# A change to a kernel

A Trainium2 kernel in raw Bass. Each change is traced through the code before it is run; then its result is given, and at the end why.

## The inputs

From the reference program:

~~~python
D_MODEL = 1024
BATCH = 1
SEQ = 256
DEPTH = 1
DEC_BATCH = 1
DEC_SEQ = 512
PAST_LEN = 128
HEAD_DIM = 64
N_ATTN_HEADS = 8
ATTN_WIDTH = N_ATTN_HEADS * HEAD_DIM
HYENA_WIDTH = D_MODEL - ATTN_WIDTH
HYENA_ORDER = 2
SHORT_CONV = 3
FILTER_EMB = 33
FILTER_BANDS = (FILTER_EMB - 1) // 2
FILTER_HIDDEN = 64
FAST_DECAY_PCT = 0.3
SLOW_DECAY_PCT = 1.5
DECAY_TARGET = 1e-2
DILATED_PATTERNS = ((128, 1), (512, 4), (2048, 16))
N_EXPERTS = 16
EC_CAPACITY = 2
D_EXPERT = 2816
NORM_EPS = 1e-6
MASK_VALUE = -1e30
IN_WIDTH = 3 * ATTN_WIDTH + 3 * HYENA_WIDTH
kernel_name = 'hymba_longnet_hyena_ec_encoder'
_drawn_inputs = setup_inputs
def setup_inputs(seed: int = 0) -> dict:
    key = jax.random.key(seed)
    ks = jax.random.split(key, 24)
    nrm = lambda k, shape, scale: jax.random.normal(k, shape, jnp.float32) * scale
    gain = lambda k, shape: 1.0 + 0.02 * jax.random.normal(k, shape, jnp.float32)
    return {
        'x_prompt': nrm(ks[0], (BATCH, SEQ, D_MODEL), 1.0),
        'x_sample': nrm(ks[1], (DEC_BATCH, DEC_SEQ, D_MODEL), 1.0),
        'norm_mix_g': gain(ks[2], (DEPTH, D_MODEL)),
        'w_in': nrm(ks[3], (DEPTH, D_MODEL, IN_WIDTH), D_MODEL ** -0.5),
        'short_w': nrm(ks[4], (DEPTH, SHORT_CONV, 3 * HYENA_WIDTH), SHORT_CONV ** -0.5),
        'short_b': nrm(ks[5], (DEPTH, 3 * HYENA_WIDTH), 0.02),
        'filt_w1': nrm(ks[6], (DEPTH, FILTER_EMB, FILTER_HIDDEN), FILTER_EMB ** -0.5),
        'filt_b1': nrm(ks[7], (DEPTH, FILTER_HIDDEN), 0.1),
        'filt_w2': nrm(ks[8], (DEPTH, FILTER_HIDDEN, FILTER_HIDDEN), FILTER_HIDDEN ** -0.5),
        'filt_b2': nrm(ks[9], (DEPTH, FILTER_HIDDEN), 0.1),
        'filt_w3': nrm(ks[10], (DEPTH, FILTER_HIDDEN, FILTER_HIDDEN), FILTER_HIDDEN ** -0.5),
        'filt_b3': nrm(ks[11], (DEPTH, FILTER_HIDDEN), 0.1),
        'filt_w4': nrm(ks[12], (DEPTH, FILTER_HIDDEN, HYENA_ORDER * 2 * HYENA_WIDTH), 0.1 * FILTER_HIDDEN ** -0.5),
        'filt_freq': gain(ks[13], (DEPTH, FILTER_HIDDEN)),
        'hyena_skip': nrm(ks[14], (DEPTH, HYENA_ORDER, HYENA_WIDTH), 1.0),
        'attn_out_g': gain(ks[15], (DEPTH, ATTN_WIDTH)),
        'hyena_out_g': gain(ks[16], (DEPTH, HYENA_WIDTH)),
        'w_out': nrm(ks[17], (DEPTH, D_MODEL, D_MODEL), D_MODEL ** -0.5),
        'norm_ffn_g': gain(ks[18], (DEPTH, D_MODEL)),
        'w_router': nrm(ks[19], (DEPTH, D_MODEL, N_EXPERTS), D_MODEL ** -0.5),
        'w_gate': nrm(ks[20], (DEPTH, N_EXPERTS, D_MODEL, D_EXPERT), D_MODEL ** -0.5),
        'w_up': nrm(ks[21], (DEPTH, N_EXPERTS, D_MODEL, D_EXPERT), D_MODEL ** -0.5),
        'w_down': nrm(ks[22], (DEPTH, N_EXPERTS, D_EXPERT, D_MODEL), D_EXPERT ** -0.5),
        'final_g': gain(ks[23], (D_MODEL,)),
    }
def setup_inputs(seed=0):
    import zlib
    import numpy as np
    out = dict(_drawn_inputs(seed))
    spreads = {}
    factors = {'filt_freq': 6.315,
     'attn_out_g': 4.315,
     'hyena_out_g': 4.484,
     'norm_ffn_g': 4.434,
     'final_g': 2.902}
    for name, (base, spread) in spreads.items():
        noise = np.random.default_rng([zlib.crc32(name.encode()), seed]).standard_normal(out[name].shape)
        drawn = base * np.exp(spread * noise) if base else spread * noise
        out[name] = jnp.asarray(drawn.astype(out[name].dtype))
    for name, factor in factors.items():
        out[name] = (out[name] * factor).astype(out[name].dtype)
    return out
~~~

## The kernel

This version passes the check below. Parts that the changes do not touch are left out, as marked.

~~~python
import math
from contextlib import ExitStack
import numpy as np
import concourse.bass as bass
from concourse import mybir
F32 = mybir.dt.float32
F32R = mybir.dt.float32r
BF16 = mybir.dt.bfloat16
U32 = mybir.dt.uint32
ALU = mybir.AluOpType
ACT = mybir.ActivationFunctionType
AX = mybir.AxisListType
P = 128
D = 1024
KD = D // P
W = 512
HEADS, DH = 8, 64
L_PROMPT, L_SAMPLE = 256, 512
TOKENS = L_PROMPT + L_SAMPLE
TILES = TOKENS // P
# ... lines 21 to 24 left out
EPS = 1e-6
FILTER_EMB, FILTER_HID, ORDER = 33, 64, 2
EXPERTS, FF = 16, 2816
CAP_SAMPLE, CAP_PROMPT = 2 * L_SAMPLE // EXPERTS, 2 * L_PROMPT // EXPERTS
SLOTS = CAP_SAMPLE + CAP_PROMPT
BIAS_OFF = L_SAMPLE - P
BIAS_W = L_SAMPLE + BIAS_OFF
WIDTHS = (512, 512, 512, 512, 512, 256)
CHUNKS = len(WIDTHS)
PARTS = [w // 256 for w in WIDTHS]
UNITS_PER_EXPERT = 3 * sum(PARTS)
UNIT_W = 2048
LEAD = 2 * PARTS[0]
W_RAW = 4
EXTRA = 3
RAW_RING, SPLIT_RING = 11, 3
FIRST_EXTRA = RAW_RING + SPLIT_RING
ALL_UNITS = EXPERTS * UNITS_PER_EXPERT
# ... lines 43 to 48 left out
def chunk_step(c):
    after = (c + 1) % CHUNKS
# ... lines 51 to 71 left out
def encoder(nc, t, out_prompt, out_sample):
    xn_dram = nc.dram_tensor("xn_rows", [TOKENS, D], F32).ap()
    y_dram = nc.dram_tensor("y_rows", [TOKENS, D], F32).ap()
    with ExitStack() as ctx:
        def sem(name):
            return ctx.enter_context(nc.semaphore(name))
        def region(name, kb, size_kb, dt=F32):
            return nc.alloc_sbuf_tensor_at(name, [P, int(size_kb * KB)], dt, offset=SBUF_BASE + int(kb * 1024))
        xreg = region("xreg", 0, 24)
# ... lines 81 to 84 left out
        breg = region("breg", 104, 96)
# ... lines 86 to 90 left out
        at = [200 * 1024]
        def sb(name, shape):
            size = 4 * int(np.prod(shape[1:]))
            tensor = nc.alloc_sbuf_tensor_at(name, shape, F32, offset=SBUF_BASE + at[0])
            at[0] += -(-size // 32) * 32
# ... lines 96 to 105 stand in the diff
        wrt = sb("wrt", [P, KD, EXPERTS])
        convw = sb("convw", [P, 4, 12])
        def view(reg, kb, shape, parts=P, dt=None):
            n = int(np.prod(shape))
            start = int(kb * KB)
            v = reg[0:parts, start:start + n]
            names = "abcd"[:len(shape)]
            if len(shape) == 1:
                return v
            return v.rearrange("p (" + " ".join(names) + ") -> p " + " ".join(names),
                               **{c: s for c, s in zip(names[:-1], shape[:-1])})
        x = view(xreg, 0, (TILES, D))
        x_early = view(breg, 36, (TILES, D))
        hT_prompt = view(hreg, 16, (KD, L_PROMPT))
        hT_sample = [reg[:, :].rearrange("p (k t) -> p k t", k=KD) for reg in h_split]
        w_raw = [view(wreg, 4 * s, (KD, P)) for s in range(W_RAW)]
        w_parts = [[w_in_split[:, (2 * s + part) * D:(2 * s + part + 1) * D].rearrange("p (k c) -> p k c", k=KD)
                    for part in range(2)] for s in range(2)]
        w_out_raw = [[view(wreg, 16, (4, W)), view(wreg, 24, (4, W))], [view(wreg, 0, (4, W)), view(hreg, 16, (4, W))]]
# ... lines 125 to 165 left out
        sp_unit = [[split[:, (2 * s + part) * UNIT_W:(2 * s + part + 1) * UNIT_W] for part in range(2)]
                   for s in range(SPLIT_RING)]
        def by_rows(unit, kind, c):
            return unit.rearrange("p (k c) -> p k c", c=(D if kind == "d" else WIDTHS[c]))
        xg = view(xreg, 0, (D,), SLOTS)
        ysc = view(xreg, 4, (D,), SLOTS)
        xeT = [xe_split[:, part * KD * SLOTS:(part + 1) * KD * SLOTS].rearrange("p (k s) -> p k s", k=KD)
               for part in range(2)]
        hsT = [ht_split[:, part * 4 * SLOTS:(part + 1) * 4 * SLOTS].rearrange("p (j s) -> p j s", j=4)
               for part in range(2)]
        h_now = view(xreg, 17, (512,), SLOTS)
        silu = view(xreg, 19, (512,), SLOTS)
        S_TILES = TILES - FIRST_TILE[1]
        affT = [view(breg, 92, (L_PROMPT,), EXPERTS), view(xreg, 16, (L_SAMPLE,), EXPERTS)]
        lmax = [view(breg, 95.25, (2,)), view(xreg, 19, (S_TILES,))]
        lsum = [view(breg, 95.375, (2,)), view(xreg, 19.125, (S_TILES,))]
        aff = [view(breg, 95.5, (2, EXPERTS)), view(xreg, 19.5, (S_TILES, EXPERTS))]
        vals = view(breg, 93, (SLOTS,), EXPERTS)
        idxu = view(breg, 93.5, (SLOTS,), EXPERTS).bitcast(U32)
        idxf = view(breg, 94, (SLOTS,), EXPERTS)
        idxT = view(xreg, 21.5, (EXPERTS + 1,), SLOTS).bitcast(U32)
        gateT = view(xreg, 22, (EXPERTS,), SLOTS)
        idx_gather = view(xreg, 22.25, (1,), SLOTS).bitcast(U32)
# ... lines 189 to 194 stand in the diff
        x_in = [sem(f"x_in{i}") for i in range(TILES)]
        ident_in, consts_in, mlp_in, bias_in, gain_in = (
            sem(n) for n in ("ident_in", "consts_in", "mlp_in", "bias_in", "gain_in"))
        w_raw_in = [sem(f"w_raw_in{s}") for s in range(W_RAW)]
        w_hi, w_lo, w_out_hi, w_out_lo = sem("w_hi"), sem("w_lo"), sem("w_out_hi"), sem("w_out_lo")
        w_out_in = [[sem(f"w_out_in{half}{kh}") for kh in range(2)] for half in range(2)]
        hy_in, w4_in = sem("hyena_tables_in"), sem("w4_in")
        act_step, dve_step = sem("act_step"), sem("dve_step")
        ssq_done, msq_done, root_done = sem("ssq_done"), sem("msq_done"), sem("root_done")
        mlp_mm, mlp_pre, mlp_sin = sem("mlp_mm"), sem("mlp_pre"), sem("mlp_sin")
        h_row, h_turned, h_hi, h_lo = (sem(n) for n in ("h_row", "h_turned", "h_hi", "h_lo"))
        proj_mm, proj_act, proj_dve = sem("proj_mm"), sem("proj_evac_act"), sem("proj_evac_dve")
        v_turned, vt_act, vt_dve = sem("v_turned"), sem("v_row_act"), sem("v_row_dve")
        score_mm, biased, exp_done = sem("score_mm"), sem("biased"), sem("exp_done")
        pt_mm, pt_done, pv_mm, attn_row = sem("pt_mm"), sem("pt_done"), sem("pv_mm"), sem("attn_row")
        pads = sem("pads")
        conv_mid, conv_done, u_turned = sem("conv_mid"), sem("conv_done"), sem("u_turned")
        ut_act, ut_dve = sem("u_row_act"), sem("u_row_dve")
        w4_done = sem("w4_done")
        job_mm, job_odd, job_read, y_done = sem("job_mm"), sem("job_odd_sums"), sem("job_read"), sem("y_done")
        mirror_read, mirror_step = sem("mirror_read"), sem("mirror_step")
        attn_normed, attn_turned, mix_hi = sem("attn_normed"), sem("attn_turned"), sem("mix_hi")
        hy_normed, hy_turned, mix_lo = sem("hy_normed"), sem("hy_turned"), sem("mix_lo")
        out_mm, res_done, y_init = sem("out_mm"), sem("residual_done"), sem("y_init")
        xn_row, xn_turned, xn_act, xn_dve, xn_out = (sem(n) for n in ("xn_row", "xn_turned", "xn_evac_act", "xn_evac_dve", "xn_out"))
        logit_mm, logit_off, logit_exp, aff_done = (sem(n) for n in ("logit_mm", "logit_off", "logit_exp", "aff_done"))
        affT_mm, chosen, chosen_mm, chosen_done = (sem(n) for n in ("affT_mm", "chosen", "chosen_mm", "chosen_done"))
        raw_in = [sem(f"raw_in{s}") for s in range(RAW_RING + EXTRA)]
        hi_done, lo_done, unit_mm = sem("hi_done"), sem("lo_done"), sem("unit_mm")
        pool_step, gathered, scattered, gate_set = (sem(n) for n in ("pool_step", "gathered", "scattered", "gate_set"))
        xe_mm, xe_hi, xe_done = sem("xe_mm"), sem("xe_hi"), sem("xe_done")
# ... lines 226 to 233 stand in the diff
                ("K", 2, 0), ("A", 3, 0), ("A", 3, 1), ("U", 2, 0), ("K", 3, 0), ("K", 3, 1),
                ("U", 3, 0), ("I", 2, 0), ("U", 3, 1), ("I", 3, 0)]
        LAST_A = JOBS.index(("A", 3, 1)) + 1
        def through(kind, q):
            return max(n + 1 for n, job in enumerate(JOBS) if job[:2] == (kind, q))
# ... lines 239 to 243 left out
        R_K, R_Q, R_U, NU, R_END = 4, 8, 12, 12, 24
# ... lines 245 to 256 left out
        def mix_place(i, hyena, part):
            dst = mixT[i // 2 % 2][part]
# ... lines 259 to 268 left out
        def _(sp):
# ... lines 270 to 359 left out
            sp.dma_start(gbc[:, :], t["norm_ffn_g"][0].partition_broadcast(P)).then_inc(gain_in, 16)
            for i in range(TILES):
# ... lines 362 to 366 left out
                sp.dma_start(y_dram[i * P:(i + 1) * P, :], x[:, i, :]).then_inc(y_init, 16)
# ... lines 368 to 371 left out
                sp.dma_start(xn_dram[i * P:(i + 1) * P, 0:W], attn[:, i, :]).then_inc(xn_out, 16)
                sp.dma_start(xn_dram[i * P:(i + 1) * P, W:D], uv[:, i, :]).then_inc(xn_out, 16)
            for n in after_second_half[1:]:
                load_unit(n, *unit_at(n))
            sp.dma_start(gbc[:, :], t["final_g"].partition_broadcast(P)).then_inc(gain_in, 16)
            start = FIRST_EXTRA + EXTRA + RAW_RING
            for n in range(RAW_RING, start):
                if FIRST_EXTRA <= n < FIRST_EXTRA + EXTRA:
                    sp.wait_ge(gathered, 16)
                else:
                    sp.wait_ge(lo_done, raw_before(n) + 1)
                load_unit(n, *unit_at(n))
            with sp.Fori(0, EXPERTS - 2) as e:
                for n in range(start, start + UNITS_PER_EXPERT):
                    kind, c, part, ahead = unit_at(n)
                    sp.wait_ge(lo_done, e * UNITS_PER_EXPERT + (raw_before(n) + 1))
                    load_unit(n, kind, c, part, e + ahead)
# ... lines 389 to 403 stand in the diff
        def _(pe):
            def filter_layer(n):
                if n == 0:
                    pe.wait_ge(mlp_in, 16 * 8)
                    pe.wait_ge(vt_act, 4)
# ... lines 409 to 411 left out
                for g in range(2):
# ... lines 413 to 415 left out
                    mm = pe.matmul(bank[6 + g][0:FILTER_HID, 0:n_pos], lhsT, rhs, start=True, stop=True)
                mm.then_inc(mlp_mm, 1)
            def turn(rows, b, turned):
                for half in range(2):
                    for k in range(4):
                        mm = pe.transpose(cols(b + half, 4, P)[:, k, :], rows[half][:, k * P:(k + 1) * P], ident[:, :])
                    mm.then_inc(turned, 1)
            pe.wait_ge(ident_in, 16)
            def project_sample(r):
                pe.wait_ge(w_lo, r + 1)
# ... lines 426 to 428 left out
                for k in range(KD):
                    for n, (w_part, h_part) in enumerate(((0, 0), (0, 1), (1, 0))):
                        mm = pe.matmul(bank[2 * (r % 2)][:, 0:L_SAMPLE], w_parts[r % 2][w_part][:, k, :],
# ... lines 432 to 434 left out
            def project_prompt(r):
                pe.wait_ge(w_raw_in[r % W_RAW], 16 * (r // W_RAW + 1))
                for k in range(KD):
                    mm = pe.matmul(bank[2 * (r % 2) + 1][:, 0:L_PROMPT], w_raw[r % W_RAW][:, k, :], hT_prompt[:, k, :],
                                   start=(k == 0), stop=(k == KD - 1))
                return mm
            def turn_v(m):
# ... lines 442 to 446 left out
                for i in range(TILES):
                    mm = pe.transpose(cols(4 + 2 * (m % 2) + i // 3, 4, P)[:, i % 3, :],
# ... lines 449 to 461 left out
            def turn_probs(u):
# ... lines 463 to 466 left out
                for j in range(n_keys // P):
                    mm = pe.transpose(cols(2 + u % 2, 4, P)[:, j, :], p_sb[u % 2][:, j * P:(j + 1) * P], ident[:, :])
                mm.then_inc(pt_mm, 1)
            def times_v(u):
# ... lines 471 to 475 left out
                for j in range(n_keys // P):
                    mm = pe.matmul(bank[4 + tile % 2][:, head * DH:(head + 1) * DH], pT[u % 2][:, j, :],
# ... lines 478 to 490 left out
            for r in range(R_U):
                mm = project_sample(r)
# ... lines 493 to 497 left out
                if r >= 2:
                    mm = project_prompt(r)
# ... lines 500 to 534 left out
            for n, (kind, q, at_tile) in enumerate(JOBS):
# ... lines 536 to 543 left out
                if kind == "A":
                    for odd in range(2):
# ... lines 546 to 551 left out
                        mm = pe.matmul(bank[b + 2 * odd + 1][:, :], h_cols, w4[:, 1, o, :], start=True, stop=True)
                if kind in "KU":
# ... lines 554 to 557 left out
                    for part in range(2):
                        table = fwd[g][:, part + (2 if kind == "K" else 0)]
                        for odd in range(2):
                            for pair in range(halves):
                                i = 2 * pair + odd
                                rhs = ab[g][:, part, i, :] if kind == "K" else uv[:, tile0 + i, :]
                                mm = pe.matmul(bank[b + 2 * part + odd][:, :],
                                               table[:, i, at_tile * P:(at_tile + 1) * P], rhs,
                                               start=(pair == 0), stop=(pair == halves - 1))
                if kind == "I":
                    for f in range(halves):
                        pe.wait_ge(y_done, ys_before(q) + f + 1)
                        for i in range(2 * halves):
                            for part in range(2):
                                mm = pe.matmul(bank[b + i][:, :], inv[g][:, part, f, i * P:(i + 1) * P],
# ... lines 573 to 575 left out
            def turn_four(src, b):
                for k in range(4):
                    mm = pe.transpose(cols(b, 4, P)[:, k, :], src[:, k * P:(k + 1) * P], ident[:, :])
# ... lines 579 to 589 left out
            def project_out(i, half):
# ... lines 591 to 596 left out
                for k in range(KD):
                    for n, (m_part, w_part) in enumerate(((0, 0), (0, 1), (1, 0))):
                        mm = pe.matmul(bank[4 + half][:, :], mixT[i // 2 % 2][m_part][:, k, (i % 2) * P:(i % 2 + 1) * P],
# ... lines 600 to 608 left out
            def logits(i):
# ... lines 610 to 612 left out
                for k in range(KD):
                    mm = pe.matmul(bank[7 - group_of(i)][:, i * EXPERTS:(i + 1) * EXPERTS], xnT[i % 2][:, k, :],
                                   wrt[:, k, :], start=(k == 0), stop=(k == KD - 1))
                mm.then_inc(logit_mm, 1)
# ... lines 617 to 619 left out
            def turn_affinities(g):
                pe.wait_ge(aff_done, g + 1)
                for i in range(GROUP_LEN[g] // P):
                    mm = pe.matmul(bank[(7, 0)[g]][0:EXPERTS, i * P:(i + 1) * P], aff[g][:, i, :], ident[:, :],
                                   start=True, stop=True)
                mm.then_inc(affT_mm, 1)
# ... lines 626 to 639 left out
                if i == TILES - 2:
                    turn_affinities(0)
            logits(TILES - 2)
            turn_xn(TILES - 1)
            logits(TILES - 1)
            turn_affinities(1)
            pe.wait_ge(chosen, 1)
            pe.matmul(bank[2][0:SLOTS, 0:EXPERTS], idxf, ident[0:EXPERTS, 0:EXPERTS], start=True, stop=True)
            pe.matmul(bank[3][0:SLOTS, 0:EXPERTS], vals, ident[0:EXPERTS, 0:EXPERTS],
                      start=True, stop=True).then_inc(chosen_mm, 1)
            def turn_in():
                for half in range(2):
                    for k in range(4):
                        mm = pe.transpose(cols(6 + half, 4, SLOTS)[:, k, :],
                                          xg[:, (4 * half + k) * P:(4 * half + k + 1) * P], ident[0:SLOTS, 0:SLOTS])
                    mm.then_inc(xe_mm, 1)
            def three_passes(out, x_hi, x_lo, w_hi, w_lo, start, stop):
# ... lines 657 to 662 stand in the diff
                if kind == "d":
                    for j in range(2):
                        jj = 2 * part + j
                        for half in range(2):
                            mm = three_passes(bank[4 + half][0:SLOTS, :], hsT[0][:, jj, :], hsT[1][:, jj, :],
                                              w_hi[:, j, half * W:(half + 1) * W], w_lo[:, j, half * W:(half + 1) * W],
                                              c == 0 and jj == 0, c == CHUNKS - 1 and jj == 2 * PARTS[c] - 1)
                else:
                    out = bank["gu".index(kind)][0:SLOTS, 0:WIDTHS[c]]
                    rows = KD // PARTS[c]
                    for k in range(rows):
                        kk = part * rows + k
                        mm = three_passes(out, xeT[0][:, kk, :], xeT[1][:, kk, :], w_hi[:, k, :], w_lo[:, k, :],
                                          kk == 0, kk == KD - 1)
                mm.then_inc(unit_mm, 1)
            def turn_hidden(c, done):
                pe.wait_ge(h_done, done + 1)
                for j in range(2 * PARTS[c]):
                    mm = pe.transpose(cols(2, 4, SLOTS)[:, j, :], h_now[:, j * P:(j + 1) * P],
                                      ident[0:SLOTS, 0:SLOTS])
                mm.then_inc(h_turned2, 1)
            def expert(e, last=False):
                count, n = e * UNITS_PER_EXPERT, LEAD
                for c in range(CHUNKS):
                    m = e * CHUNKS + (c + 1)
                    after = (c + 1) % CHUNKS
                    more = not (last and c == CHUNKS - 1)
                    if more:
                        if c == CHUNKS - 1:
                            pe.wait_ge(xe_done, e + 2)
                        pe.wait_ge(silu_done, m)
                        for part in range(PARTS[after]):
                            multiply(n, "g", after, part, count + n)
                            n += 1
                        pe.wait_ge(h_done, m)
                        for part in range(PARTS[after]):
                            multiply(n, "u", after, part, count + n)
                            n += 1
                    if c == CHUNKS - 2 and not last:
                        pe.wait_ge(gathered, e * 16 + 32)
                        pe.wait_ge(xe_done, e + 1)
                        turn_in()
# ... lines 705 to 715 stand in the diff
            pe.wait_ge(xe_done, 1)
            pe.wait_ge(lo_done, SPLIT_RING)
            for n in range(LEAD):
                kind, c, part, _ = unit_at(n)
                multiply(n, kind, c, part, n)
            turn_hidden(0, 0)
            with pe.Fori(0, EXPERTS - 1) as e:
                expert(e)
            expert(EXPERTS - 1, last=True)
        @block.scalar
        def _(act):
            def square_sum(src, col, junk):
                if col >= 1:
                    act.wait_ge(ssq_done, col)
                act.activation(junk, src, ACT.Square, accum_out=ssq[:, col:col + 1]).then_inc(ssq_done, 1)
            def take_root(n, c0, count):
                act.wait_ge(msq_done, n)
                act.activation(root[:, c0:c0 + count], msq[:, c0:c0 + count], ACT.Sqrt).then_inc(root_done, 1)
# ... lines 734 to 764 left out
            def probabilities(u):
# ... lines 766 to 769 left out
                act.activation(p_sb[u % 2][:, 0:n_keys], s_sb[u % 2][:, 0:n_keys], ACT.Exp,
                               bias=negmax[:, u:u + 1], scale=-1.0,
                               accum_out=den[:, u:u + 1]).then_inc(exp_done, 1)
            for r in range(R_U):
# ... lines 774 to 781 left out
                dst = (vT[r % 2] if r < R_K else (kT if r < R_Q else qT)[:, r % 4, :])[:, L_PROMPT:TOKENS]
                act.activation(dst, bank[2 * (r % 2)][:, 0:L_SAMPLE], ACT.Copy,
                               scale=(-(DH ** -0.5) if r >= R_Q else 1.0)).then_inc(proj_act, 1)
# ... lines 785 to 791 left out
            def rows_of_u(r):
                act.wait_ge(u_turned, 2 * r + 1)
                part, m = divmod(r, 4)
                dst = uv if part == 0 else x12[:, part - 1]
# ... lines 796 to 873 left out
            def hi_part(n, e):
# ... lines 875 to 880 left out
                act.copy(sp_unit[n % SPLIT_RING][0], raw[slot]).then_inc(hi_done, 1)
            def tokens_hi(count):
                for half in range(2):
                    act.wait_ge(xe_mm, count * 2 + 1 + half)
                    act.copy(xeT[0][:, 4 * half:4 * half + 4, :], cols(6 + half, 4, SLOTS)).then_inc(xe_hi, 1)
            def hidden_hi(c, count):
                act.wait_ge(h_turned2, count)
                act.copy(hsT[0][:, 0:2 * PARTS[c], :], cols(2, 2 * PARTS[c], SLOTS)).then_inc(hs_hi, 1)
            def gate_silu(c):
                act.activation(silu[:, 0:WIDTHS[c]], bank[0][0:SLOTS, 0:WIDTHS[c]], ACT.Silu).then_inc(silu_done, 1)
            def expert(e, last=False):
                n = LEAD
                left = UNITS_PER_EXPERT if last else 1 << 30
                for c in range(CHUNKS):
                    m = e * CHUNKS + (c + 1)
                    after = (c + 1) % CHUNKS
                    more = not (last and c == CHUNKS - 1)
# ... lines 898 to 911 stand in the diff
                                       scale=gate_now).then_inc(ysc_done, 1)
                    if more:
                        hidden_hi(after, m + 1)
            act.sem_inc(ysc_done, 2)
            act.wait_ge(xn_out, 32 * TILES)
            act.wait_ge(out_mm, 2 * TILES)
            for n in range(SPLIT_RING):
# ... lines 919 to 921 left out
            for n in range(LEAD):
                hi_part(n + SPLIT_RING, 0)
                if n == PARTS[0] - 1:
                    act.wait_ge(unit_mm, n + 1)
                    gate_silu(0)
            hidden_hi(0, 1)
            expert(0)
# ... lines 929 to 940 stand in the diff
            def step(ins):
                steps[0] += 1
                ins.then_inc(dve_step, 1)
                dve.wait_ge(dve_step, steps[0])
            def filter_arguments(n):
# ... lines 946 to 950 left out
                for g in range(2):
                    lo, n_pos = FIRST_TILE[g] * P, GROUP_LEN[g]
                    ins = dve.tensor_scalar(mlp_y[:, lo:lo + n_pos], bank[6 + g][0:FILTER_HID, 0:n_pos],
                                            mlp_b[:, n:n + 1], mlp_b[:, 3:4], ALU.add, ALU.mult)
                step(ins)
                step(dve.tensor_scalar(mlp_k, mlp_y, 1.0 / (2.0 * math.pi), ROUND_MAGIC, ALU.mult, ALU.add))
                step(dve.tensor_scalar(mlp_k, mlp_k, ROUND_MAGIC, None, ALU.subtract))
                step(dve.scalar_tensor_tensor(mlp_y, mlp_k, -TWO_PI_HI, mlp_y, ALU.mult, ALU.add))
                step(dve.scalar_tensor_tensor(mlp_y, mlp_k, -TWO_PI_LO, mlp_y, ALU.mult, ALU.add))
                dve.tensor_scalar(mlp_y, mlp_y, PI_IN, -PI_IN, ALU.min, ALU.max).then_inc(mlp_pre, 1)
            def mean_square(c0, count, width, n_sums):
                dve.wait_ge(ssq_done, n_sums)
                dve.tensor_scalar(msq[:, c0:c0 + count], ssq[:, c0:c0 + count], 1.0 / width, EPS,
                                  ALU.mult, ALU.add).then_inc(msq_done, 1)
            def inverse_root(n, c0, count):
                dve.wait_ge(root_done, n)
                step(dve.reciprocal(rinv[:, c0:c0 + count], root[:, c0:c0 + count]))
            def normed(dst, src, col, gain, done):
                dve.scalar_tensor_tensor(dst, src, rinv[:, col:col + 1], gain, ALU.mult, ALU.mult).then_inc(done, 1)
            def h_low_parts(i):
# ... lines 971 to 976 left out
                for half in range(2):
                    dve.wait_ge(h_hi, FIRST_TILE[1] + 2 * i0 + half + 1)
                    ks, ts = slice(4 * half, 4 * half + 4), slice(i0 * P, (i0 + 1) * P)
                    ins = dve.tensor_tensor(hT_sample[1][:, ks, ts], cols(4 + 2 * (i % 2) + half, 4, P),
# ... lines 981 to 1011 left out
            for r in range(R_U):
# ... lines 1013 to 1022 left out
                dst = (vT[r % 2] if r < R_K else (kT if r < R_Q else qT)[:, r % 4, :])[:, 0:L_PROMPT]
# ... lines 1024 to 1122 left out
            for n, (kind, q, at_tile) in enumerate(JOBS):
# ... lines 1124 to 1141 left out
                if kind == "A":
                    for odd in range(2):
                        for part in range(2):
                            i = 2 * at_tile + odd
                            ins = dve.tensor_tensor(ab[g][:, part, i, :], bank[b + 2 * odd + part][:, :],
                                                    decay[:, tile0 + i, :], ALU.mult)
                    ins.then_inc(job_read, 1)
                if kind == "K":
                    for part in range(2):
# ... lines 1151 to 1153 left out
                        ins = dve.tensor_tensor(kf[g][:, 2 + part, at_tile, :], first, second, ALU.subtract)
# ... lines 1155 to 1158 left out
                if kind == "I":
                    for i in range(2 * half_tiles(q)):
                        ins = dve.tensor_tensor(uv[:, tile0 + i, :], bank[b + i][:, :], x12[:, o, tile0 + i, :],
# ... lines 1162 to 1200 left out
            for i in range(TILES):
# ... lines 1202 to 1209 left out
                for half in range(2):
                    dve.wait_ge(out_mm, 2 * i + half + 1)
                    dve.tensor_tensor(x[:, i, half * W:(half + 1) * W], x[:, i, half * W:(half + 1) * W],
                                      bank[4 + half][:, :], ALU.add).then_inc(res_done, 1)
                if i >= 1:
                    xn_columns(i - 1)
                mean_square(N_FFN + i, 1, D, N_FFN + i + 1)
                inverse_root(10 + i, N_FFN + i, 1)
                if i == 0:
                    dve.wait_ge(gain_in, 64)
                normed(attn[:, i, :], x[:, i, 0:W], N_FFN + i, gbc[:, 0:W], xn_row)
                normed(uv[:, i, :], x[:, i, W:D], N_FFN + i, gbc[:, W:D], xn_row)
            xn_columns(TILES - 1)
            dve.wait_ge(y_init, 16 * TILES)
            softmax(1)
            choose(1)
            dve.tensor_scalar(idxf[:, 0:CAP_SAMPLE], idxu[:, 0:CAP_SAMPLE], float(L_PROMPT), None,
# ... lines 1227 to 1233 stand in the diff
                s = n % SPLIT_RING
                dve.tensor_tensor(sp_unit[s][1], raw[later_place(n, e)[0]], sp_unit[s][0].bitcast(F32),
                                  ALU.subtract).then_inc(lo_done, 1)
            def hidden(c):
                dve.tensor_tensor(h_now[:, 0:WIDTHS[c]], bank[1][0:SLOTS, 0:WIDTHS[c]], silu[:, 0:WIDTHS[c]],
                                  ALU.mult).then_inc(h_done, 1)
            def tokens_lo(count):
                dve.wait_ge(xe_hi, count * 2)
                for half in range(2):
                    ks = slice(4 * half, 4 * half + 4)
                    ins = dve.tensor_tensor(xeT[1][:, ks, :], cols(6 + half, 4, SLOTS), xeT[0][:, ks, :].bitcast(F32),
                                            ALU.subtract)
                ins.then_inc(xe_done, 1)
            def hidden_lo(c, count):
                dve.wait_ge(hs_hi, count)
                js = 2 * PARTS[c]
                dve.tensor_tensor(hsT[1][:, 0:js, :], cols(2, js, SLOTS), hsT[0][:, 0:js, :].bitcast(F32),
                                  ALU.subtract).then_inc(hs_done, 1)
            def expert(e, last=False):
                n = LEAD
                left = UNITS_PER_EXPERT if last else 1 << 30
                for c in range(CHUNKS):
                    m = e * CHUNKS + (c + 1)
                    after = (c + 1) % CHUNKS
                    more = not (last and c == CHUNKS - 1)
                    u_end = 2 * PARTS[after]
# ... lines 1260 to 1280 stand in the diff
                if n == LEAD - 2:
                    dve.wait_ge(unit_mm, LEAD)
                    dve.wait_ge(silu_done, 1)
                    hidden(0)
            hidden_lo(0, 1)
            expert(0)
# ... lines 1287 to 1297 stand in the diff
                pool.wait_ge(w_out_hi, 2 * half + kh + 1)
                pool.tensor_tensor(w_out_parts[half][1][kh], w_out_raw[half][kh],
                                   w_out_parts[half][0][kh].bitcast(F32), ALU.subtract).then_inc(w_out_lo, 1)
            for n, (kind, q, f) in enumerate(JOBS):
                if kind != "U":
# ... lines 1303 to 1310 left out
                pool.tensor_tensor(y3, ums, kmc, ALU.mult).then_inc(mirror_step, 1)
                pool.wait_ge(mirror_step, 4 * done + 1)
                pool.tensor_tensor(ums, ums, kms, ALU.mult).then_inc(mirror_step, 1)
                pool.wait_ge(mirror_read, done + 1)
                pool.tensor_tensor(umc, umc, kmc, ALU.mult).then_inc(mirror_step, 1)
# ... lines 1316 to 1321 left out
            for n in range(SPLIT_RING):
                pool.wait_ge(hi_done, n + 1)
                pool.tensor_tensor(sp_unit[n][1], raw[n], sp_unit[n][0].bitcast(F32), ALU.subtract).then_inc(lo_done, 1)
            last_row = pool.to_reg(TOKENS - 1)
            def gather(index_set, count):
                pool.wait_ge(xn_out, 32 * TILES)
                pool.wait_ge(index_set, count)
                pool.indirect_dma_start(xg, None, xn_dram, bass.IndirectOffsetOnAxis(ap=idx_gather, axis=0),
                                        bounds_check=last_row).then_inc(gathered, 16)
# ... lines 1331 to 1337 stand in the diff
                pool.wait_ge(xe_mm, e * 2 + 4)
                pool.tensor_copy(idx_gather, idxT[:, bass.ds(e + 1, 1)]).then_inc(pool_step, 1)
                gather(pool_step, e * 2 + 4)
                pool.wait_ge(y_init, 16 * TILES)
                pool.wait_ge(ysc_done, e * 2 + 4)
# ... lines 1343 to 1349 stand in the diff
    dist = np.abs(np.arange(P)[:, None] - (np.arange(BIAS_W)[None, :] - BIAS_OFF))
    count = np.zeros(dist.shape)
    for window, dil in PATTERNS:
        count += (dist % dil == 0) & (dist // dil <= window // (2 * dil))
    slopes = 2.0 ** (-8.0 * (np.arange(HEADS) + 1) / HEADS)
    ln = np.log(np.maximum(count, 1))
    table = np.where(count[:, None] > 0, slopes[None, :, None] * dist[:, None] - ln[:, None], -NEG)
# ... lines 1357 to 1359 left out
    deltas = np.linspace(math.log(1e-2) / 0.3, math.log(1e-2) / 1.5, W, dtype=f32)
    for length in GROUP_LEN:
        pos = np.linspace(0.0, 1.0, length, dtype=f32)[:, None]
        wpos = f32(2.0 * math.pi) * np.arange(length, dtype=f32)[:, None] / f32(length)
        feats.append(np.concatenate([pos, np.cos(bands * wpos), -np.sin(bands * wpos)], axis=1))
# ... lines 1365 to 1370 left out
        half = np.pi * np.outer(n + 0.5, f) / length
# ... lines 1372 to 1392 left out
~~~

## The check

Each version is built for the chip and then run in the instruction-level simulator with its race detector on. The run must end, and the outputs must be finite and agree with the reference within bounds. A version can fail by a data race, a semaphore race, a deadlock, NaN or inf, wrong values, a read of memory that it has not written, or a refusal by the build. The simulator fills memory that was never written with NaN and refuses most reads of bytes that still belong to an earlier tile.

## Change 1, to the kernel above

~~~diff
--- before.py
+++ after.py
@@ -96,10 +96,10 @@
             return tensor
         ident = sb("ident", [P, P])
         gbc = sb("gbc", [P, D])
-        ssq = sb("ssq", [P, 30])
-        msq = sb("msq", [P, 30])
-        root = sb("root", [P, 30])
-        rinv = sb("rinv", [P, 30])
+        ssq = sb("ssq", [P, 32])
+        msq = sb("msq", [P, 32])
+        root = sb("root", [P, 32])
+        rinv = sb("rinv", [P, 32])
         negmax = sb("negmax", [P, TILES * HEADS])
         den = sb("den", [P, TILES * HEADS])
         rden = sb("rden", [P, TILES * HEADS])
@@ -189,6 +189,7 @@
         idx_scatter = view(xreg, 22.5, (1,), SLOTS).bitcast(U32)
         gate_now = view(xreg, 22.75, (1,), SLOTS)
         yfin = view(hreg, 0, (TILES, D))
+        fin_junk = view(breg, 88, (W,)).bitcast(BF16)
         bank = [ctx.enter_context(nc.psum_tensor(f"bank{i}", [P, 512], F32)) for i in range(8)]
         def cols(b, n, w, parts=P):
             return bank[b][0:parts, 0:n * w].rearrange("p (n w) -> p n w", n=n)
@@ -226,8 +227,11 @@
         silu_done, h_done, h_turned2 = sem("silu_done"), sem("h_done"), sem("expert_h_turned")
         hs_hi, hs_done, ysc_done = sem("hs_hi"), sem("hs_done"), sem("ysc_done")
         yfin_in = [sem(f"yfin_in{i}") for i in range(TILES)]
-        fin_row, out_done = sem("fin_row"), sem("out_done")
-        N_X, N_MIX, N_HY, N_FFN, N_FIN = 0, 6, 12, 18, 24
+        fin_rinv, fin_row_dve, fin_row_pool = (sem(n) for n in ("fin_rinv", "fin_row_dve", "fin_row_pool"))
+        half_mm, y_rows_in, last_rows = (sem(n) for n in ("last_half_mm", "y_rows_in", "last_rows"))
+        early_out, out_done = sem("early_out"), sem("out_done")
+        N_X, N_MIX, N_HY, N_FFN, N_FIN, N_LAST = 0, 6, 12, 18, 24, 30
+        FIRST_Y_LOAD, FIRST_Y_SQUARE, POOL_ROWS = ALL_UNITS - 12, ALL_UNITS - 18, 3
         HY = [(0, 0), (1, 0), (0, 1), (1, 1)]
         JOBS = [("A", 0, 0), ("A", 1, 0), ("A", 1, 1), ("K", 0, 0), ("U", 0, 0), ("K", 1, 0), ("K", 1, 1),
                 ("U", 1, 0), ("I", 0, 0), ("U", 1, 1), ("A", 2, 0), ("I", 1, 0),
@@ -389,15 +393,22 @@
             for n in range(start + (EXPERTS - 2) * UNITS_PER_EXPERT, ALL_UNITS):
                 sp.wait_ge(lo_done, raw_before(n) + 1)
                 load_unit(n, *unit_at(n))
-            sp.wait_ge(scattered, 16 * EXPERTS)
-            for i in range(TILES):
-                sp.dma_start(yfin[:, i, :], y_dram[i * P:(i + 1) * P, :]).then_inc(yfin_in[i], 16)
-            for i in range(TILES):
+                i = n - FIRST_Y_LOAD
+                if 0 <= i < TILES:
+                    if i == 0:
+                        sp.wait_ge(scattered, 16 * (EXPERTS - 1))
+                    sp.dma_start(yfin[:, i, :], y_dram[i * P:(i + 1) * P, :]).then_inc(yfin_in[i], 16)
+            def store_rows(i):
                 g = group_of(i)
                 dst = (out_prompt, out_sample)[g][0, (i - FIRST_TILE[g]) * P:(i - FIRST_TILE[g] + 1) * P, :]
-                sp.wait_ge(fin_row, i + 1)
-                sp.dma_start(dst, yfin[:, i, :]).then_inc(out_done, 16)
-            sp.wait_ge(out_done, 16 * TILES)
+                sp.dma_start(dst, yfin[:, i, :]).then_inc(early_out, 16)
+            for n in range(POOL_ROWS):
+                sp.wait_ge(fin_row_dve, n + 1)
+                store_rows(POOL_ROWS + n)
+                sp.wait_ge(fin_row_pool, n + 1)
+                store_rows(n)
+            sp.wait_ge(early_out, 16 * TILES)
+            sp.wait_ge(out_done, 32)
             sp.wait_ge(y_init, 16 * TILES)
             sp.wait_ge(xn_out, 32 * TILES)
         @block.tensor
@@ -657,6 +668,15 @@
                 pe.matmul(out, x_hi, w_hi, start=start, stop=False)
                 pe.matmul(out, x_hi, w_lo, start=False, stop=False)
                 return pe.matmul(out, x_lo, w_hi, start=False, stop=stop)
+            def multiply_last(n, c, count):
+                w_hi, w_lo = (by_rows(sp_unit[n % SPLIT_RING][half], "d", c) for half in range(2))
+                pe.wait_ge(lo_done, count + 1)
+                for half in range(2):
+                    for j in range(2):
+                        mm = three_passes(bank[4 + half][0:SLOTS, :], hsT[0][:, j, :], hsT[1][:, j, :],
+                                          w_hi[:, j, half * W:(half + 1) * W], w_lo[:, j, half * W:(half + 1) * W],
+                                          False, j == 1)
+                    mm.then_inc(half_mm, 1)
             def multiply(n, kind, c, part, count):
                 w_hi, w_lo = (by_rows(sp_unit[n % SPLIT_RING][half], kind, c) for half in range(2))
                 pe.wait_ge(lo_done, count + 1)
@@ -705,11 +725,13 @@
                     if c == 0:
                         pe.wait_ge(ysc_done, e * 2 + 2)
                     pe.wait_ge(hs_done, m)
+                    if not more:
+                        multiply_last(n, c, count + n)
+                        return
                     for part in range(PARTS[c]):
                         multiply(n, "d", c, part, count + n)
                         n += 1
-                    if more:
-                        turn_hidden(after, m)
+                    turn_hidden(after, m)
             pe.sem_inc(xe_mm, 2)
             pe.wait_ge(gathered, 16)
             turn_in()
@@ -898,14 +920,20 @@
                     for i, (kind, _, part, _) in enumerate(chunk_step(c) if more else chunk_step(c)[-PARTS[c]:]):
                         if n + SPLIT_RING < left:
                             hi_part(n + SPLIT_RING, e)
+                            i_row = e * UNITS_PER_EXPERT + n + SPLIT_RING - FIRST_Y_SQUARE if last else -1
+                            if 0 <= i_row < TILES:
+                                act.wait_ge(yfin_in[i_row], 16)
+                                square_sum(yfin[:, i_row, :], N_FIN + i_row, fin_junk)
                         n += 1
                         if kind == "g" and part == PARTS[after] - 1:
                             act.wait_ge(unit_mm, e * UNITS_PER_EXPERT + n)
                             act.wait_ge(h_done, m)
                             gate_silu(after)
+                            if last and after == CHUNKS - 1:
+                                take_root(16, N_FIN, TILES)
                         if kind == "u" and c == CHUNKS - 2 and not last:
                             tokens_hi(e + 2)
-                    if c == CHUNKS - 1:
+                    if c == CHUNKS - 1 and not last:
                         act.wait_ge(unit_mm, e * UNITS_PER_EXPERT + n)
                         act.wait_ge(gate_set, e + 1)
                         act.activation(ysc[:, 0:W], bank[4][0:SLOTS, :], ACT.Copy,
@@ -929,12 +957,14 @@
             with act.Fori(1, EXPERTS - 1) as e:
                 expert(e)
             expert(EXPERTS - 1, last=True)
-            act.wait_ge(scattered, 16 * EXPERTS)
-            act.wait_ge(gathered, 16 * (EXPERTS + 1))
-            for i in range(TILES):
-                act.wait_ge(yfin_in[i], 16)
-                square_sum(yfin[:, i, :], N_FIN + i, xreg[:, 0:W].bitcast(BF16))
-                take_root(16 + i, N_FIN + i, 1)
+            for half in range(2):
+                act.wait_ge(ysc_done, 2 * EXPERTS + 1 + half)
+                act.wait_ge(ssq_done, N_LAST + half)
+                act.activation(fin_junk[0:SLOTS, half * W:(half + 1) * W], ysc[:, half * W:(half + 1) * W], ACT.Square,
+                               accum_out=ssq[0:SLOTS, N_LAST + half:N_LAST + half + 1]).then_inc(ssq_done, 1)
+            act.wait_ge(msq_done, 18)
+            act.activation(root[0:SLOTS, N_LAST:N_LAST + 1], msq[0:SLOTS, N_LAST + 1:N_LAST + 2],
+                           ACT.Sqrt).then_inc(root_done, 1)
         @block.vector
         def _(dve):
             steps = [0]
@@ -1227,7 +1257,9 @@
                               ALU.add).then_inc(chosen, 1)
             dve.wait_ge(chosen_mm, 1)
             dve.tensor_copy(idxT[:, 0:EXPERTS], bank[2][0:SLOTS, 0:EXPERTS])
-            dve.tensor_copy(idxT[:, EXPERTS:EXPERTS + 1], bank[2][0:SLOTS, EXPERTS - 1:EXPERTS])
+            dve.tensor_scalar(idxT[0:CAP_SAMPLE, EXPERTS:EXPERTS + 1], bank[2][0:CAP_SAMPLE, EXPERTS - 1:EXPERTS],
+                              float(-L_PROMPT), None, ALU.add)
+            dve.tensor_copy(idxT[CAP_SAMPLE:SLOTS, EXPERTS:EXPERTS + 1], bank[2][CAP_SAMPLE:SLOTS, EXPERTS - 1:EXPERTS])
             dve.tensor_copy(gateT, bank[3][0:SLOTS, 0:EXPERTS]).then_inc(chosen_done, 1)
             def lo_part(n, e):
                 dve.wait_ge(hi_done, e * UNITS_PER_EXPERT + (n + 1))
@@ -1260,21 +1292,31 @@
                     for i, (kind, _, part, _) in enumerate(chunk_step(c) if more else chunk_step(c)[-PARTS[c]:]):
                         if n + SPLIT_RING < left:
                             lo_part(n + SPLIT_RING, e)
+                            if last and e * UNITS_PER_EXPERT + n + SPLIT_RING == ALL_UNITS - 6:
+                                mean_square(N_FIN, TILES, D, N_FIN + TILES)
                         n += 1
                         if more and i == u_end - 2:
                             dve.wait_ge(unit_mm, e * UNITS_PER_EXPERT + (n + 1))
                             dve.wait_ge(silu_done, m + 1)
                             dve.wait_ge(h_turned2, m)
                             hidden(after)
+                            if last and after == CHUNKS - 1:
+                                dve.wait_ge(root_done, 16)
+                                dve.reciprocal(rinv[:, N_FIN:N_LAST], root[:, N_FIN:N_LAST]).then_inc(fin_rinv, 1)
+                                dve.wait_ge(fin_rinv, 1)
+                                dve.wait_ge(gain_in, 80)
+                                final_row(POOL_ROWS)
                         if kind == "u" and c == CHUNKS - 2 and not last:
                             tokens_lo(e + 2)
-                    if c == CHUNKS - 1:
+                    if c == CHUNKS - 1 and not last:
                         dve.wait_ge(unit_mm, e * UNITS_PER_EXPERT + n)
                         dve.wait_ge(gate_set, e + 1)
                         dve.tensor_scalar(ysc[:, W:D], bank[5][0:SLOTS, :], gate_now, None,
                                           ALU.mult).then_inc(ysc_done, 1)
                     if more:
                         hidden_lo(after, m + 1)
+            def final_row(i):
+                normed(yfin[:, i, :], yfin[:, i, :], N_FIN + i, gbc[:, :], fin_row_dve)
             tokens_lo(1)
             for n in range(LEAD):
                 lo_part(n + SPLIT_RING, 0)
@@ -1287,11 +1329,25 @@
             with dve.Fori(1, EXPERTS - 1) as e:
                 expert(e)
             expert(EXPERTS - 1, last=True)
-            dve.wait_ge(gain_in, 80)
-            for i in range(TILES):
-                mean_square(N_FIN + i, 1, D, N_FIN + i + 1)
-                inverse_root(16 + i, N_FIN + i, 1)
-                normed(yfin[:, i, :], yfin[:, i, :], N_FIN + i, gbc[:, :], fin_row)
+            for i in range(POOL_ROWS + 1, TILES):
+                final_row(i)
+            dve.wait_ge(gate_set, EXPERTS)
+            dve.wait_ge(y_rows_in, 16)
+            for half in range(2):
+                dve.wait_ge(half_mm, half + 1)
+                dve.scalar_tensor_tensor(ysc[:, half * W:(half + 1) * W], bank[4 + half][0:SLOTS, :], gate_now,
+                                         xg[:, half * W:(half + 1) * W], ALU.mult, ALU.add).then_inc(ysc_done, 1)
+            a, b = N_LAST, N_LAST + 1
+            dve.wait_ge(ssq_done, N_LAST + 1)
+            dve.tensor_scalar(msq[0:SLOTS, a:b], ssq[0:SLOTS, a:b], 1.0 / D, EPS, ALU.mult, ALU.add).then_inc(msq_done, 1)
+            dve.wait_ge(msq_done, 17)
+            dve.wait_ge(ssq_done, N_LAST + 2)
+            dve.scalar_tensor_tensor(msq[0:SLOTS, b:b + 1], ssq[0:SLOTS, b:b + 1], 1.0 / D, msq[0:SLOTS, a:b],
+                                     ALU.mult, ALU.add).then_inc(msq_done, 1)
+            dve.wait_ge(root_done, 17)
+            step(dve.reciprocal(rinv[0:SLOTS, a:b], root[0:SLOTS, a:b]))
+            dve.scalar_tensor_tensor(ysc, ysc, rinv[0:SLOTS, a:b], gbc[0:SLOTS, :],
+                                     ALU.mult, ALU.mult).then_inc(last_rows, 1)
         @block.gpsimd
         def _(pool):
             def w_out_low(half, kh):
@@ -1331,7 +1387,7 @@
             pool.wait_ge(chosen_done, 1)
             pool.tensor_copy(idx_gather, idxT[:, 0:1]).then_inc(pool_step, 2)
             gather(pool_step, 2)
-            with pool.Fori(0, EXPERTS) as e:
+            with pool.Fori(0, EXPERTS - 1) as e:
                 pool.tensor_copy(gate_now, gateT[:, bass.ds(e, 1)]).then_inc(gate_set, 1)
                 pool.tensor_copy(idx_scatter, idxT[:, bass.ds(e, 1)]).then_inc(pool_step, 1)
                 pool.wait_ge(gathered, e * 16 + 16)
@@ -1343,7 +1399,24 @@
                 pool.indirect_dma_start(y_dram, bass.IndirectOffsetOnAxis(ap=idx_scatter, axis=0), ysc, None,
                                         bounds_check=last_row, compute_op=ALU.add).then_inc(scattered, 16)
                 pool.wait_ge(scattered, e * 16 + 16)
-            pool.wait_ge(gathered, 16 * (EXPERTS + 1))
+            pool.tensor_copy(gate_now, gateT[:, EXPERTS - 1:EXPERTS]).then_inc(gate_set, 1)
+            pool.wait_ge(gathered, 16 * EXPERTS)
+            pool.wait_ge(xe_mm, 2 * EXPERTS + 2)
+            pool.indirect_dma_start(xg, None, y_dram, bass.IndirectOffsetOnAxis(ap=idx_gather, axis=0),
+                                    bounds_check=last_row).then_inc(y_rows_in, 16)
+            pool.wait_ge(fin_rinv, 1)
+            pool.wait_ge(gain_in, 80)
+            for i in range(POOL_ROWS):
+                pool.scalar_tensor_tensor(yfin[:, i, :], yfin[:, i, :], rinv[:, N_FIN + i:N_FIN + i + 1], gbc[:, :],
+                                          ALU.mult, ALU.mult).then_inc(fin_row_pool, 1)
+            last_sample, last_prompt = pool.to_reg(L_SAMPLE - 1), pool.to_reg(L_PROMPT - 1)
+            pool.wait_ge(early_out, 16 * TILES)
+            pool.wait_ge(last_rows, 1)
+            pool.indirect_dma_start(out_sample[0], bass.IndirectOffsetOnAxis(ap=idxT[0:CAP_SAMPLE, EXPERTS:EXPERTS + 1], axis=0),
+                                    ysc[0:CAP_SAMPLE, :], None, bounds_check=last_sample).then_inc(out_done, 16)
+            pool.indirect_dma_start(out_prompt[0], bass.IndirectOffsetOnAxis(ap=idxT[CAP_SAMPLE:SLOTS, EXPERTS:EXPERTS + 1], axis=0),
+                                    ysc[CAP_SAMPLE:SLOTS, :], None, bounds_check=last_prompt).then_inc(out_done, 16)
+            pool.wait_ge(out_done, 32)
 def shape_tables():
     f32 = np.float32
     tables = {"ident": np.eye(P, dtype=f32)}
~~~

### Trace

1. Hunks in order.
   - `ssq`, `msq`, `root`, `rinv` widen from 30 to 32 columns.
   - New view `fin_junk` at `breg` 88 KB.
   - New semaphores `fin_rinv`, `fin_row_dve`, `fin_row_pool`, `half_mm`, `y_rows_in`, `last_rows`, `early_out`; `fin_row` goes. New constants `N_LAST`, `FIRST_Y_LOAD`, `FIRST_Y_SQUARE`, `POOL_ROWS`.
   - SP: `yfin` loads move into the last unit loop; stores go through `early_out`.
   - PE: `multiply_last` for the final down unit, banks 4 and 5, `half_mm`.
   - ACT: row squares and `take_root` inside the last expert; a two-half tail over `ysc`.
   - DVE: `idxT` column 16 becomes a local index; `mean_square`, reciprocal and row 3 inside the last expert; a new tail.
   - Pool: loop of 15, gather of `y_dram` into `xg`, rows 0 to 2, two scatters into the outputs.

2. Space and constants. 30 columns are 120 bytes and 32 are 128; `sb` rounds both to 128, so nothing moves. `PARTS` = [2,2,2,2,2,1], so 33 units per expert, `ALL_UNITS` = 528, `LEAD` = 4, `FIRST_Y_LOAD` = 516, `FIRST_Y_SQUARE` = 510. The listed semaphores come to about 140 against the 256 on the core, of which some are reserved. Some may be unseen, but the growth is six.

3. Does early `yfin` overwrite a live raw slot? `yfin` is `hreg` 0 to 24 KB; the definition of `raw` is left out. `raw_in` is a Python list and the slots inside `Fori` are static, so the steady ring must divide 33: 11 slots, not 14. `start` = 14 + 3 + 11 = 28 agrees: units 14 to 16 use the extras once and unit 28 is the first after them to follow an 11-step predecessor. The extras are dead by expert 15 whatever region holds them. Eleven slots fill 88 KB, just below `fin_junk` (88 to 90), and `vals` starts at 93. The split ring needs 48 KB, and 24 to 104 KB has room for that beside 24 KB of `yfin`. No printed line shows a clash; the exact placement stays unseen.

4. Can the loads and squares block each other? Tile i is loaded after unit 516+i, whose raw predecessor is 505+i. ACT reaches square i after `hi_part` of unit 510+i (n = 12+i). DVE reaches `lo_part` of 505+i at n = 7+i, needing only earlier ACT work, already issued. Tile 5 needs unit 510's low part, while ACT waits at unit 515. Tile 0 also waits `scattered` at 240: Pool's e=14 iteration needs `ysc_done` 32, which is 2 + 2*15, produced at the end of expert 14. No cycle.

5. Sums and roots. `square_sum` waits `ssq_done` 24..29 and leaves 30. DVE's `mean_square(N_FIN, TILES, D, 30)` runs where 495 + n + 3 = 522, n = 24. ACT's `take_root(16, ...)` is in c = 4, n = 28, so `msq_done` 16 comes from an earlier DVE point. The old calls began at 16 too, so 15 is the prior count. DVE then waits `root_done` 16 after `hidden(5)`, and ACT issues that root right after `gate_silu(5)`. `u_end - 2` = 0 for that chunk, reached once. `final_row` is defined after `expert` but before `expert(0)` is called, so the closure resolves.

6. Who orders `yfin` for DVE and Pool? ACT waits each `yfin_in`, squares, increments `ssq_done`; DVE waits 30. Pool waits `fin_rinv`, raised by DVE afterwards. Both wait `gain_in` 80 for `gbc`. DVE handles rows 3, 4, 5 and Pool 0, 1, 2; SP waits each counter n+1 and stores `POOL_ROWS + n` and n. `early_out` ends at 96. These are disjoint rows.

7. Is Pool's `scalar_tensor_tensor` legal? All its operands are SBUF with a [P,1] fp32 scalar, so the ban on PSUM for this engine is not touched. The Trainium skill does not say whether this form exists on GpSimd; it names `tensor_tensor` and `tensor_copy`. A residual build risk remains.

8. PE tail. For the last expert n runs 4, 10, 16, 22, 28, 32; the final unit is 527, waits `lo_done` 528, and 32 % 3 = 2 is also 527 % 3. `multiply_last` uses j = 0, 1 with start False, continuing banks 4 and 5 opened at c = 0. No later wait needs the missing `unit_mm` increment: ACT and DVE skip their c = 5 waits when `last`, and `n + 3 < 33` stops slot reuse. `half_mm` rises on the last matmul of each bank; matmuls complete in order, and DVE reads bank 4 while PE writes bank 5, so no bank conflict.

9. Pool counts. Initial `pool_step` 2, then 2 per trip: e = 14 gathers column 15 at 32. `gathered` reaches 256; PE's e = 14 wait is 14*16 + 32 = 256. After the loop `xe_mm` 34 = 2 + 2*16 means expert 15's transposes have read `xg`, so the `y_dram` gather may overwrite it. The loop ended on `scattered` 240, so those rows hold experts 0 to 14. SP's concurrent accesses are reads. `idx_gather` still holds column 15. `gate_now` is overwritten only after `ysc_done` 32, when its readers have finished.

10. DVE tail. It waits `gate_set` 16, `y_rows_in` 16 and `half_mm`. The earlier scatter's read of `ysc` is ordered through Pool's `scattered` wait before the gather. One PSUM tensor input per instruction is legal. `ysc_done` reaches 33 and 34, matching ACT's `2 * EXPERTS + 1 + half`. ACT waits `ssq_done` 30 and 31 and leaves 32, so `fin_junk` and the sums are serial. `msq` a = ssq/D + EPS at `msq_done` 17, b adds the second half at 18; the root reads column 31 and writes column 30, and `root_done` is 17. The in-place scaling of `ysc` follows ACT's reads through `root_done`.

11. Do the final indices fit? `idxf[:, 0:CAP_SAMPLE]` adds 256, so partitions 0 to 63 are sample and 64 to 95 prompt. Column 16 subtracts 256 on the first 64 and copies the other 32, both starting on quadrant boundaries, exact in fp32. Does the old reader of column 16 survive? `bass.ds(e + 1, 1)` now tops out at 15. Bounds 511 and 255 match the outputs. Could the scatters race the stores? `pool.wait_ge(early_out, 16 * TILES)` precedes them, and they target two tensors. Rows within one expert's choice are distinct, and unselected rows keep the early result, which is complete without expert 15.

12. Removed waits. SP's `scattered` 256 and the end waits on `gathered` 272 go with the sixteenth scatter and seventeenth gather. `out_done` 32 is awaited on both SP and Pool.

13. Weighing. No printed line gives a fault. The riskiest new access is the output scatter over rows already stored, closed by `pool.wait_ge(early_out, 16 * TILES)`; next is `yfin` written while units still stream, closed by the 11-slot reading of the ring. The remaining doubts are the unseen placement and the Pool instruction's form. The forecast is a pass.

Verdict before the run: it passes the check (chance of passing: 77 in 100).

### Result

The version was refused by the build.

~~~text
ValueError: I-6868: Engine Pool is invalid for TensorScalarPtr instruction. Must be DVE. A scalar_tensor_tensor runs only on the Vector engine (DVE), and the compiler refuses the program. Use nc.vector.scalar_tensor_tensor
  line 1463, in kernel: encoder(nc, aps, *outs)
  line 1351, in encoder: @block.gpsimd
  line 1410, in _: pool.scalar_tensor_tensor(yfin[:, i, :], yfin[:, i, :], rinv[:, N_FIN + i:N_FIN + i + 1], gbc[:, :],
~~~

## Trying a fix

Step 7 left this form as a build risk; I-6868 confirms it. Line 1410, `pool.scalar_tensor_tensor`, is change 1's only Pool use of this form. Pool needs `tensor_tensor`, which it already runs; ACT can apply `rinv` beforehand, as it applied `gate_now`, with a semaphore between them. Rows 0 to 2 stay off DVE.

~~~diff
--- before.py
+++ after.py
@@ -230,5 +230,5 @@
         fin_rinv, fin_row_dve, fin_row_pool = (sem(n) for n in ("fin_rinv", "fin_row_dve", "fin_row_pool"))
         half_mm, y_rows_in, last_rows = (sem(n) for n in ("last_half_mm", "y_rows_in", "last_rows"))
-        early_out, out_done = sem("early_out"), sem("out_done")
+        early_out, out_done, fin_scaled = sem("early_out"), sem("out_done"), sem("fin_scaled")
         N_X, N_MIX, N_HY, N_FFN, N_FIN, N_LAST = 0, 6, 12, 18, 24, 30
         FIRST_Y_LOAD, FIRST_Y_SQUARE, POOL_ROWS = ALL_UNITS - 12, ALL_UNITS - 18, 3
@@ -958,4 +958,8 @@
                 expert(e)
             expert(EXPERTS - 1, last=True)
+            act.wait_ge(fin_rinv, 1)
+            for i in range(POOL_ROWS):
+                act.activation(yfin[:, i, :], yfin[:, i, :], ACT.Copy,
+                               scale=rinv[:, N_FIN + i:N_FIN + i + 1]).then_inc(fin_scaled, 1)
             for half in range(2):
                 act.wait_ge(ysc_done, 2 * EXPERTS + 1 + half)
@@ -1405,9 +1409,8 @@
             pool.indirect_dma_start(xg, None, y_dram, bass.IndirectOffsetOnAxis(ap=idx_gather, axis=0),
                                     bounds_check=last_row).then_inc(y_rows_in, 16)
-            pool.wait_ge(fin_rinv, 1)
             pool.wait_ge(gain_in, 80)
             for i in range(POOL_ROWS):
-                pool.scalar_tensor_tensor(yfin[:, i, :], yfin[:, i, :], rinv[:, N_FIN + i:N_FIN + i + 1], gbc[:, :],
-                                          ALU.mult, ALU.mult).then_inc(fin_row_pool, 1)
+                pool.wait_ge(fin_scaled, i + 1)
+                pool.tensor_tensor(yfin[:, i, :], yfin[:, i, :], gbc[:, :], ALU.mult).then_inc(fin_row_pool, 1)
             last_sample, last_prompt = pool.to_reg(L_SAMPLE - 1), pool.to_reg(L_PROMPT - 1)
             pool.wait_ge(early_out, 16 * TILES)
~~~

Pool now issues only `tensor_tensor`. `fin_rinv` follows all row squares, so ACT may overwrite rows 0 to 2; `fin_scaled` reaches 3 and orders Pool behind each write. DVE raises `fin_rinv` before its last tail, and ACT reaches its wait after issuing `hidden_hi` for the last chunk, so no cycle appears. One semaphore is added. The build stopped early, so unseen placement of `yfin` and `fin_junk`, and the output scatters, remain untested risks. Chance of passing: 73 in 100.

The patched version was refused by the build.

~~~text
AssertionError: indirect_dma_start: the index AP on xreg_49 can start at SBUF partition 64, but it must start at partition 0. The chip reads the indices correctly only from there. Put the indices in a tile or slice that starts at partition 0, such as idx[:n]. This check applies only to the index AP.
  line 1466, in kernel: encoder(nc, aps, *outs)
  line 1355, in encoder: @block.gpsimd
  line 1420, in _: pool.indirect_dma_start(out_prompt[0], bass.IndirectOffsetOnAxis(ap=idxT[CAP_SAMPLE:SLOTS, EXPERTS:EXPERTS + 1], axis=0),
~~~

### A second try, on top of the first

The first fault is gone: the build passes the Pool row loop and stops at line 1420, a second refusal that the first one hid. The index operand `idxT[CAP_SAMPLE:SLOTS, EXPERTS:EXPERTS + 1]` starts at partition 64, because `CAP_SAMPLE` is 2 * 512 // 16 = 64; the message requires an index start at partition 0. It exempts the data operand, so `ysc[CAP_SAMPLE:SLOTS, :]` may stay. Change 1 introduced this sliced index; the sample scatter starts at 0. A repair can bring expert 15's 32 prompt indices to partitions 0 to 31. A matmul with `idxf[:, CAP_SAMPLE:SLOTS]` as its stationary operand does so before `chosen_mm`, and DVE then fills a new column 17 of `idxT`. No other printed index operand starts above partition 0.

~~~diff
--- before.py
+++ after.py
@@ -184,5 +184,5 @@
         idxu = view(breg, 93.5, (SLOTS,), EXPERTS).bitcast(U32)
         idxf = view(breg, 94, (SLOTS,), EXPERTS)
-        idxT = view(xreg, 21.5, (EXPERTS + 1,), SLOTS).bitcast(U32)
+        idxT = view(xreg, 21.5, (EXPERTS + 2,), SLOTS).bitcast(U32)
         gateT = view(xreg, 22, (EXPERTS,), SLOTS)
         idx_gather = view(xreg, 22.25, (1,), SLOTS).bitcast(U32)
@@ -657,4 +657,6 @@
             pe.wait_ge(chosen, 1)
             pe.matmul(bank[2][0:SLOTS, 0:EXPERTS], idxf, ident[0:EXPERTS, 0:EXPERTS], start=True, stop=True)
+            pe.matmul(bank[2][0:CAP_PROMPT, EXPERTS:2 * EXPERTS], idxf[:, CAP_SAMPLE:SLOTS],
+                      ident[0:EXPERTS, 0:EXPERTS], start=True, stop=True)
             pe.matmul(bank[3][0:SLOTS, 0:EXPERTS], vals, ident[0:EXPERTS, 0:EXPERTS],
                       start=True, stop=True).then_inc(chosen_mm, 1)
@@ -1264,5 +1266,6 @@
             dve.tensor_scalar(idxT[0:CAP_SAMPLE, EXPERTS:EXPERTS + 1], bank[2][0:CAP_SAMPLE, EXPERTS - 1:EXPERTS],
                               float(-L_PROMPT), None, ALU.add)
-            dve.tensor_copy(idxT[CAP_SAMPLE:SLOTS, EXPERTS:EXPERTS + 1], bank[2][CAP_SAMPLE:SLOTS, EXPERTS - 1:EXPERTS])
+            dve.tensor_copy(idxT[0:CAP_PROMPT, EXPERTS + 1:EXPERTS + 2],
+                            bank[2][0:CAP_PROMPT, 2 * EXPERTS - 1:2 * EXPERTS])
             dve.tensor_copy(gateT, bank[3][0:SLOTS, 0:EXPERTS]).then_inc(chosen_done, 1)
             def lo_part(n, e):
@@ -1418,5 +1421,5 @@
             pool.indirect_dma_start(out_sample[0], bass.IndirectOffsetOnAxis(ap=idxT[0:CAP_SAMPLE, EXPERTS:EXPERTS + 1], axis=0),
                                     ysc[0:CAP_SAMPLE, :], None, bounds_check=last_sample).then_inc(out_done, 16)
-            pool.indirect_dma_start(out_prompt[0], bass.IndirectOffsetOnAxis(ap=idxT[CAP_SAMPLE:SLOTS, EXPERTS:EXPERTS + 1], axis=0),
+            pool.indirect_dma_start(out_prompt[0], bass.IndirectOffsetOnAxis(ap=idxT[0:CAP_PROMPT, EXPERTS + 1:EXPERTS + 2], axis=0),
                                     ysc[CAP_SAMPLE:SLOTS, :], None, bounds_check=last_prompt).then_inc(out_done, 16)
             pool.wait_ge(out_done, 32)
~~~

Row 15 of `idxf`, columns 64 to 95, lands at partitions 0 to 31 of bank 2's column 31, and in column 17 of `idxT`. The second start clears only status bits; both products are complete and use disjoint columns. Eighteen columns take 72 bytes before `gateT`, 512 bytes on. `chosen_mm` follows both matmuls. The remaining risks are the unseen buffer placement and the data operand at partition 64, which the message seems to allow. Chance of passing: 76 in 100.

The patched version passed the check.

The run confirms that the patched version builds and passes the check, though it was not run on a chip. The patch cures both faults. It gives up Pool's single pass per row: ACT now scales rows 0 to 2 after its last expert. It adds one small matmul. No hunk was tested alone. The first forecast's "Pool now issues only `tensor_tensor`" is false, since Pool also issues `tensor_copy` and indirect DMAs.

## Why change 1 failed

Two rules decide the case, and both come from the build's messages. An instruction form must be one that its issuing engine accepts: `scalar_tensor_tensor` belongs to DVE, wherever its operands lie. The index operand of an indirect DMA must start at partition 0, while its data operand may start higher.

Before change 1 the final rows were scaled on DVE through `normed`, and every printed indirect DMA took `idx_gather` or `idx_scatter`, views of `SLOTS` partitions that start at partition 0.

On a chip. The build refuses this version, so no program exists and nothing reaches a chip.

The trace in hindsight. Step 7 went wrong. It reached the deciding line, then checked only that the operands were in SBUF and the scalar was [P,1]. It left the engine question as "A residual build risk remains", and step 13 carried that to a pass. Operand placement does not decide whether an engine has an instruction.

The printed code gave a warning. Every earlier printed `scalar_tensor_tensor` is on `dve`, while Pool's printed elementwise compute calls are `tensor_tensor` and `tensor_copy`. The call was a new form for that engine and deserved the first rank among the risks.

Step 11 missed the second fault. It checked the values in column 16 of `idxT`, the bounds and the start partitions of the DVE writes, but not where the prompt scatter's index operand starts. That operand was new too: every index operand printed before it starts at partition 0.

Step 2's count was also loose. The printed semaphores after change 1 come to 129, not about 140. The ordering arguments of steps 4 to 6 and 8 to 10 did not bear on either refusal. The failing version was never simulated; only the patched version was.

To carry over. When a change moves work from one engine to another, check each instruction form against what the new engine accepts, apart from where its operands lie. `scalar_tensor_tensor` is refused on Pool, while an ACT Copy with a per-partition `scale` followed by a Pool `tensor_tensor` builds. Start the index operand of every indirect DMA at partition 0, also when the DMA is one part of a split by partitions; the data operand may stay where it is.
